# A change to a kernel

A Trainium2 kernel in Tile. Each change is traced through the code before it is run; then its result is given, and at the end why.

## The inputs

From the reference program:

~~~python
D_MODEL = 1024
BATCH = 1
SEQ = 1024
DEPTH = 2
GRID_W = 64
CTX_LEN = 256
N_EVEN = (DEPTH + 1) // 2
N_ODD = DEPTH // 2
EPS = 1e-6
ROPE_THETA = 10000.0
Q_BLOCK = 128
MOD_STD = 0.5
D_RNN = D_MODEL // 2
LRU_BLOCKS = 8
LRU_BS = D_RNN // LRU_BLOCKS
LRU_CONV_W = 4
LRU_PAD = (1, 2)
RG_C = 8.0
LRU_A_MIN = 0.9
LRU_A_MAX = 0.999
MLA_HEADS = 8
MLA_NOPE = 64
MLA_ROPE = 32
MLA_V = (D_MODEL - D_RNN) // MLA_HEADS
MLA_Q_RANK = 3 * D_MODEL // 8
MLA_KV_RANK = D_MODEL // 4
IN_AB = 2 * D_RNN + MLA_Q_RANK + MLA_KV_RANK + MLA_ROPE
DIFF_HEADS = 8
DIFF_DH = D_MODEL // (2 * DIFF_HEADS)
IN_C = 3 * D_MODEL
D_FF = 2816
FFN_CONV_W = 3
FFN_PAD = (1, 1)
kernel_name = 'hybrid_rglru_mla_diffattn_convffn_dit'
~~~

The reference program's inputs, by name, type and shape:

~~~text
x: float32 [1, 1024, 1024]
c: float32 [1, 1024]
ctx: float32 [1, 256, 1024]
c_ctx: float32 [1024]
w_mod: float32 [2, 1024, 6144]
b_mod: float32 [2, 6144]
g_norm1: float32 [2, 1024]
g_norm2: float32 [2, 1024]
w_in_ab: float32 [1, 1024, 1696]
lru_conv_w: float32 [1, 4, 512]
lru_conv_b: float32 [1, 512]
lru_gate_w: float32 [1, 2, 2, 8, 64, 64]
lru_gate_b: float32 [1, 2, 2, 512]
lru_lambda: float32 [1, 2, 512]
mla_g_q: float32 [1, 384]
mla_g_kv: float32 [1, 256]
mla_w_uq: float32 [1, 384, 768]
mla_w_ukv: float32 [1, 256, 1024]
mla_gq_nope: float32 [1, 64]
mla_gk_nope: float32 [1, 64]
mla_gq_rope: float32 [1, 32]
mla_gk_rope: float32 [1, 32]
w_out_ab: float32 [1, 1024, 1024]
w_in_c: float32 [1, 1024, 3072]
diff_gq: float32 [1, 64]
diff_gk: float32 [1, 64]
diff_lam: float32 [1, 4, 64]
diff_g_out: float32 [1, 128]
w_out_c: float32 [1, 1024, 1024]
ffn_w_up: float32 [2, 1024, 5632]
ffn_conv_w: float32 [2, 3, 2816]
ffn_conv_b: float32 [2, 2816]
ffn_w_down: float32 [2, 2816, 1024]
~~~

## The kernel

This version passes the check below. Parts that the changes do not touch are left out, as marked.

~~~python
import math
from contextlib import ExitStack
import numpy as np
import concourse.bass as bass
import concourse.bacc as bacc
import concourse.tile as tile
from concourse import mybir
from concourse.masks import make_identity
from concourse.bass_utils import run_bass_kernel_spmd
F32 = mybir.dt.float32
F32R = mybir.dt.float32r
AF = mybir.ActivationFunctionType
ALU = mybir.AluOpType
AX = mybir.AxisListType
MUL, ADD, SUB = ALU.mult, ALU.add, ALU.subtract
P = 128
D = 1024
KT = D // P
SEQ, CTX = 1024, 256
NTX, NTC = SEQ // P, CTX // P
NT = NTX + NTC
TOK = SEQ + CTX
EPS = 1e-6
DFF = 2816
NF = DFF // P
# ... lines 26 to 33 left out
for _name, _w in (
    ("c", 8), ("cc", 8), ("g1", 16), ("g2", 16), ("lcw", 16), ("lcb", 4),
    ("lgb", 16), ("lam", 8), ("gq", 3), ("gkv", 2), ("gqn", 1), ("gkn", 1),
    ("gout", 1), ("fcw", 2 * 3 * NF), ("fcb", 2 * NF),
# ... lines 38 to 41 left out
class K:
    def __init__(self, tc, io):
        self.tc, self.nc, self.io = tc, tc.nc, io
    def sb(self, stack, name, **kw):
        return stack.enter_context(self.tc.tile_pool(name=name, bufs=1, reuse_waits="tile", **kw))
    def ps(self, stack, name):
        return self.sb(stack, name, space=bass.MemoryType.PSUM)
    def round_to(self, eng, out, x):
        nc = self.nc
        if eng == "p":
            nc.gpsimd.tensor_scalar(out, x, 1.0, 1.0, op0=MUL, op1=MUL)
        elif eng == "a":
            nc.scalar.copy(out, x)
        else:
            nc.vector.tensor_copy(out, x)
# ... lines 57 to 63 stand in the diff
        pool = pool or self.W
        hi = pool.tile([P, 1024], F32R, tag="wh", bufs=bufs, name="wh")
        lo = pool.tile([P, 1024], F32R, tag="wl", bufs=bufs, name="wl")
        self.round_to(heng, hi[:, :n], raw[:, :n])
        self.rest(leng, lo[:, :n], raw[:, :n], hi[:, :n])
        return hi, lo
    def mm3(self, out, a, b, start, stop):
        mm = self.nc.tensor.matmul
        mm(out, a[0], b[0], start=start, stop=False)
        mm(out, a[1], b[0], start=False, stop=False)
        mm(out, a[0], b[1], start=False, stop=stop)
    def rstd(self, pool, ms, n, p=P):
# ... lines 76 to 81 left out
        nc.vector.tensor_scalar(t[:p, :n], t[:p, :n], -0.5, 1.5, op0=MUL, op1=ADD)
# ... lines 83 to 88 left out
    def mod_chunk_pe(self, l, ch):
        nc, io = self.nc, self.io
        ps = self.PS.tile([P, 2, 512], F32, tag="p2", bufs=4, name="modps")
        brow = self.S.tile([1, 512], F32, tag="brow", bufs=1, name="brow")
        nc.sync.dma_start(brow, io["b_mod"][l:l + 1, ch * 512:(ch + 1) * 512])
        for u in range(4):
            raw = self.W.tile([P, 1024], F32, tag="wr", bufs=3, name="wr")
            nc.sync.dma_start(raw, io["w_mod"][l, ch, u])
            for kk in range(2):
                nc.tensor.matmul(ps[0:2, 0, :], self.sc[:, 2 * u + kk, :], raw[:, kk * 512:(kk + 1) * 512],
# ... lines 99 to 111 left out
    def mod_chunk_dve(self, pool, l, ch, nctx):
        nc, io = self.nc, self.io
        acc = [pool.tile([P, 512], F32, tag=f"macc{c}", bufs=1, name="macc") for c in range(nctx)]
        for c in range(nctx):
            nc.gpsimd.memset(acc[c], 0.0)
            nc.sync.dma_start(acc[c][0:1, :], io["b_mod"][l:l + 1, ch * 512:(ch + 1) * 512])
        for u in range(4):
            raw = self.W.tile([P, 1024], F32, tag="wr", bufs=3, name="wr")
            nc.sync.dma_start(raw, io["w_mod"][l, ch, u])
            for kk in range(2):
                for c in range(nctx):
                    nc.vector.scalar_tensor_tensor(acc[c], raw[:, kk * 512:(kk + 1) * 512],
                                                   self.sc[:, 2 * u + kk, c:c + 1], acc[c], op0=MUL, op1=ADD)
        which = ch // 2
        ps = self.PS.tile([P, 2, 512], F32, tag="p2", bufs=4, name="modps")
# ... lines 127 to 137 left out
    def mod_finish(self, l, half, c):
        a = self.C.tile([P, 8], F32, tag=f"A{l}{half}{c}", name="A")
        b = self.C.tile([P, 8], F32, tag=f"B{l}{half}{c}", name="B")
        o = 24 * half
        self.nc.vector.scalar_tensor_tensor(a, self.mcol[l][:, o + 8:o + 16, c], 1.0,
                                            self.col("g1" if half == 0 else "g2", 8 * l, 8), op0=ADD, op1=MUL)
        self.nc.vector.tensor_copy(b, self.mcol[l][:, o:o + 8, c])
        return a, b
    def ga(self, pool, l, half, c, tag):
# ... lines 147 to 171 stand in the diff
        def t(nm):
            return S.tile([P, 8], F32, tag="lp_" + nm, name=nm)
        ng, e, z, z2, s = t("ng"), t("e"), t("z"), t("z2"), t("s")
        nc.vector.tensor_scalar(ng, lam, -1.0, None, op0=MUL)
        nc.vector.tensor_tensor(e, lam, ng, op=ALU.min)
        nc.scalar.activation(e, e, AF.Exp)
        nc.vector.tensor_scalar(z, e, 2.0, None, op0=ADD)
# ... lines 179 to 183 left out
        for k in range(n - 2, 0, -2):
            nc.vector.tensor_mul(s, s, z2)
            nc.vector.tensor_scalar(s, s, 1.0 / k, None, op0=ADD)
        nc.vector.tensor_mul(s, s, z)
        nc.vector.tensor_scalar(ng, ng, 0.0, None, op0=ALU.max)
        nc.vector.scalar_tensor_tensor(s, s, 2.0, ng, op0=MUL, op1=ADD)
# ... lines 190 to 193 left out
    def lru(self, L, f, xr, gel):
        nc = self.nc
        xc = L.tile([P, TOK], F32, tag="xc", name="xc")
        nc.vector.tensor_scalar(xc, xr, self.col("lcw", 4 * f + 1), self.col("lcb", f), op0=MUL, op1=ADD)
        for tap, sh in ((0, -1), (2, 1), (3, 2)):
            for s, e in ((0, SEQ), (SEQ, TOK)):
                o0, o1 = (s - sh, e) if sh < 0 else (s, e - sh)
                nc.vector.scalar_tensor_tensor(xc[:, o0:o1], xr[:, o0 + sh:o1 + sh], self.col("lcw", 4 * f + tap),
                                               xc[:, o0:o1], op0=MUL, op1=ADD)
        xh = L.tile([P, TOK], F32R, tag="xh", name="xh")
        xl = L.tile([P, TOK], F32R, tag="xl", name="xl")
        self.round_to("p", xh, xc)
        self.rest("v", xl, xc, xh)
        gh, gl = self.unit(self.io["gate_w"][f])
        H = []
        for d in range(2):
            gates = []
            for g in range(2):
                out = L.tile([P, TOK], F32, tag=f"gate{g}", bufs=2 if g == 0 else 1, name="gate")
                gs = slice((2 * d + g) * P, (2 * d + g + 1) * P)
                w = (gh[:, gs], gl[:, gs])
                pa = self.PS.tile([P, 2, 512], F32, tag="p2", bufs=4, name="gpa")
                pb = self.PS.tile([P, 2, 512], F32, tag="p2", bufs=4, name="gpb")
                for o, c0, n in ((pa[:, 0, :], 0, 512), (pa[:, 1, :], 512, 512), (pb[:, 0, :256], 1024, 256)):
                    self.mm3(o, w, (xh[:, c0:c0 + n], xl[:, c0:c0 + n]), True, True)
                b = self.col("lgb", (2 * d + g) * 4 + f)
                nc.scalar.activation(out[:, 0:SEQ], pa.rearrange("p a b -> p (a b)"), AF.Sigmoid, bias=b)
                nc.scalar.activation(out[:, SEQ:TOK], pb[:, 0, :256], AF.Sigmoid, bias=b)
# ... lines 222 to 224 left out
            a = L.tile([P, TOK], F32, tag="a", name="a")
# ... lines 226 to 229 left out
            nc.vector.scalar_tensor_tensor(r, a, 1.0, r, op0=ADD, op1=MUL)
            nc.vector.tensor_mul(i, i, r)
            h = L.tile([P, TOK], F32, tag=f"h{d}", name="h")
            if d == 0:
                nc.vector.tensor_tensor_scan(h[:, SEQ:], a[:, SEQ:], i[:, SEQ:], 0.0, MUL, ADD)
# ... lines 235 to 244 left out
    def rope(self, pool, src, Ct, St, dst, H, half, eng):
# ... lines 246 to 250 left out
        eng.tensor_tensor(A, src, Ct.unsqueeze(1).to_broadcast(bc), op=MUL)
        eng.tensor_tensor(B, src, St.unsqueeze(1).to_broadcast(bc), op=MUL)
        def hv(t, i):
            return t.rearrange("p h (x y n) -> p h x y n", x=2, y=2)[:, :, :, i, :]
        for x in range(2):
# ... lines 256 to 258 left out
            eng.tensor_tensor(ax(dst, 1), ax(A, 1), ax(B, 0), op=ADD)
    def evacT(self, hi, lo, ps, scale):
        nc = self.nc
        if scale is None:
            nc.scalar.copy(hi, ps)
            self.rest("v", lo, ps, hi)
        else:
            nc.scalar.activation(hi, ps, AF.Copy, scale=scale)
            nc.vector.scalar_tensor_tensor(lo, ps, scale, hi.bitcast(F32), op0=MUL, op1=SUB)
    def layer0_front(self):
        nc, io, tc = self.nc, self.io, self.tc
        with ExitStack() as st:
            U = self.sb(st, "u0")
            uh = U.tile([P, KT, TOK], F32R, name="uh")
            ul = U.tile([P, KT, TOK], F32R, name="ul")
            with ExitStack() as st2:
                F = self.sb(st2, "front0")
                for ch in (2, 3, 0, 1):
                    self.mod_chunk_pe(0, ch)
                AB = [self.mod_finish(0, 0, c) for c in range(2)]
                for t in range(NT):
                    xt = F.tile([P, D], F32, tag="x", bufs=3, name="x")
                    nc.scalar.dma_start(xt, self.h0(t))
                    self.normT(F, xt, AB[t >= NTX], uh, ul, t * P)
            self.lru_prep()
            with ExitStack() as st2:
                L = self.sb(st2, "lru")
                def proj(f):
                    w = self.unit(io["w_in_fm"][f])
                    pa = self.PS.tile([P, 2, 512], F32, tag="p2", bufs=4, name="xpa")
                    pb = self.PS.tile([P, 2, 512], F32, tag="p2", bufs=4, name="xpb")
                    for o, c0, n in ((pa[:, 0, :], 0, 512), (pa[:, 1, :], 512, 512), (pb[:, 0, :256], 1024, 256)):
                        for k in range(KT):
                            self.mm3(o, [x[:, k * P:(k + 1) * P] for x in w],
                                     (uh[:, k, c0:c0 + n], ul[:, k, c0:c0 + n]), k == 0, k == KT - 1)
                    return pa.rearrange("p a b -> p (a b)"), pb[:, 0, :256]
                for f in range(4):
                    pa, pb = proj(f)
                    xr = L.tile([P, TOK], F32, tag="xr", name="xr")
                    nc.scalar.copy(xr[:, :SEQ], pa)
                    nc.scalar.copy(xr[:, SEQ:], pb)
                    pa, pb = proj(4 + f)
                    gel = L.tile([P, TOK], F32, tag="gel", bufs=2, name="gel")
                    nc.scalar.activation(gel[:, :SEQ], pa, AF.Gelu_apprx_tanh)
                    nc.scalar.activation(gel[:, SEQ:], pb, AF.Gelu_apprx_tanh)
                    self.lru(L, f, xr, gel)
                for wname, c0, n, per in (("w_in_q", 0, 384, 2), ("w_in_kv", 384, 288, 3)):
                    us = []
                    for u in range((KT + per - 1) // per):
                        kn = min(per, KT - u * per)
                        us.append(self.unit(io[wname][u][:, :kn * n]))
                    for t in range(NT):
                        ps = self.PS.tile([P, 2, 512], F32, tag="p2", bufs=4, name="latp")
                        for k in range(KT):
                            w = us[k // per]
                            o = (k % per) * n
                            self.mm3(ps[:, 0, :n], (uh[:, k, t * P:(t + 1) * P], ul[:, k, t * P:(t + 1) * P]),
                                     [x[:, o:o + n] for x in w], k == 0, k == KT - 1)
                        lt = L.tile([P, 384], F32, tag="lat", bufs=2, name="lat")
                        nc.scalar.copy(lt[:, :n], ps[:, 0, :n])
                        nc.sync.dma_start(self.lat_d[t * P:(t + 1) * P, c0:c0 + n], lt[:, :n])
    def mla_up(self):
        nc, io = self.nc, self.io
# ... lines 322 to 328 stand in the diff
            cos = M.tile([P, NTX, 32], F32, tag="cos", name="cos")
            sin = M.tile([P, NTX, 32], F32, tag="sin", name="sin")
            nc.sync.dma_start(cos, io["rope_mla"][0])
            nc.sync.dma_start(sin, io["rope_mla"][1])
            for nm in ("mla_gq_rope", "mla_gk_rope"):
                g = M.tile([P, 32], F32, tag="g" + nm, name="g")
                nc.sync.dma_start(g, io[nm].to_broadcast([P, 32]))
                C = M.tile([P, NTX, 32], F32, tag="C" + nm, name="Ct")
                Sn = M.tile([P, NTX, 32], F32, tag="S" + nm, name="St")
                nc.vector.tensor_mul(C, cos, g.unsqueeze(1).to_broadcast([P, NTX, 32]))
                nc.vector.tensor_mul(Sn, sin, g.unsqueeze(1).to_broadcast([P, NTX, 32]))
                tabs[nm] = (g, C, Sn)
            def post(t, pv, nope_out, rope_in, r, nm, H, rope_out):
                g, C, Sn = tabs[nm]
                if t < NTX:
# ... lines 344 to 346 left out
            for t in range(NT):
                lat = M.tile([P, 672], F32, tag="lat", bufs=3, name="lat")
                nc.sync.dma_start(lat, self.lat_d[t * P:(t + 1) * P, :])
                sq = M.tile([P, 1024], F32, tag="sq", bufs=2, name="sq")
                ss = M.tile([P, 3], F32, tag="ss3", bufs=2, name="ss3")
                for j, (c0, n) in enumerate(((0, 384), (384, 256), (640, 32))):
                    nc.scalar.activation(sq[:, :n], lat[:, c0:c0 + n], AF.Square, accum_out=ss[:, j:j + 1])
                    nc.vector.tensor_scalar(ss[:, j:j + 1], ss[:, j:j + 1], 1.0 / n, EPS, op0=MUL, op1=ADD)
                r3 = self.rstd(M, ss, 3)
                for j, (c0, n) in enumerate(((0, 384), (384, 256), (640, 32))):
                    nc.vector.tensor_scalar(lat[:, c0:c0 + n], lat[:, c0:c0 + n], r3[:, j:j + 1], None, op0=MUL)
                ps = self.PS.tile([P, 2, 512], F32, tag="p2", bufs=4, name="latT")
                psv = ps.rearrange("p a (b c) -> p (a b) c", c=P)
# ... lines 360 to 362 left out
                for k in range(5):
                    g = self.col("gq", k) if k < 3 else self.col("gkv", k - 3)
                    nc.tensor.transpose(psv[:, k, :], lat[:, k * P:(k + 1) * P], self.ident)
                    nc.vector.tensor_scalar(lv[:, k, :], psv[:, k, :], g, None, op0=MUL)
                nc.scalar.copy(lh, lv)
                self.rest("v", ll, lv, lh)
                pq = self.PS.tile([P, 2, 512], F32, tag="p2", bufs=4, name="pq")
                for b in range(2):
                    for k in range(3):
                        self.mm3(pq[:, b, :384], (lh[:, k, :], ll[:, k, :]),
                                 [x[:, b * 384:(b + 1) * 384] for x in uq[k]], k == 0, k == 2)
                pk = self.PS.tile([P, 2, 512], F32, tag="p2", bufs=4, name="pk")
                for b in range(2):
                    for k in range(2):
                        self.mm3(pk[:, b, :], (lh[:, 3 + k, :], ll[:, 3 + k, :]),
                                 [x[:, b * 512:(b + 1) * 512] for x in ukv[k]], k == 0, k == 1)
                ms = M.tile([P, 24], F32, tag="ms", bufs=2, name="ms")
                s4 = sq[:, :768].rearrange("p (a b) -> p a b", a=2)
                nc.scalar.activation(s4, pq[:, :, :384], AF.Square)
# ... lines 382 to 386 left out
                nc.scalar.activation(sq2, kv4[:, :, 0:64], AF.Square)
                nc.vector.reduce_sum(ms[:, 16:24], sq2, axis=AX.X)
                nc.vector.tensor_scalar(ms[:, 0:8], ms[:, 0:8], 1.0 / 64, EPS, op0=MUL, op1=ADD)
                nc.vector.tensor_scalar(ms[:, 8:16], ms[:, 8:16], 1.0 / 32, EPS, op0=MUL, op1=ADD)
# ... lines 391 to 416 left out
    def headsT(self, M, x, scale, dst, t):
        nc = self.nc
        ps = self.PS.tile([P, 2, 512], F32, tag="p2", bufs=4, name="hT")
        psv = ps.rearrange("p a (b c) -> p (a b) c", c=P)
# ... lines 421 to 425 left out
    def mla_attn(self):
        nc, tc = self.nc, self.tc
        with ExitStack() as st:
            A = self.sb(st, "att0")
            PS = self.ps(st, "att0p")
# ... lines 431 to 439 left out
            def emit(op, p):
# ... lines 441 to 443 left out
                ncol = nk * P
# ... lines 445 to 454 left out
                if op == "o":
                    os = A.tile([P, 256], F32, tag="os", bufs=2, name="os")
                    nc.scalar.copy(os, X["po"][:, :256])
# ... lines 458 to 462 left out
                Y = units.setdefault((p, i), {})
                if op[0] == "S":
                    j = "abc".index(op[1])
                    c0 = 512 * j
                    n = min(512, ncol - c0)
                    if j == 0:
                        Y["S"] = PS.tile([P, 1536], F32, tag="S", bufs=2, name="S")
                    if n > 0:
                        b0 = k0 * P + c0
                        q, k = heads[h]["q"], heads[h]["k"]
                        self.mm3(Y["S"][:, c0:c0 + n], [q[:, x, t * P:(t + 1) * P] for x in range(2)],
                                 [k[:, x, b0:b0 + n] for x in range(2)], True, True)
                elif op[0] == "m":
                    Y["m"] = A.tile([P, 1], F32, tag="m", bufs=4, name="m")
                    nc.vector.tensor_reduce(Y["m"], Y["S"][:, :ncol], axis=AX.X, op=ALU.max, negate=True)
                elif op[0] == "e":
                    Y["p"] = A.tile([P, TOK], F32, tag="p", bufs=4, name="p")
                    Y["s"] = A.tile([P, 1], F32, tag="s", bufs=4, name="s")
                    nc.scalar.activation(Y["p"][:, :ncol], Y["S"][:, :ncol], AF.Exp, bias=Y["m"], accum_out=Y["s"])
# ... lines 482 to 484 left out
                elif op[0] == "n":
                    nc.gpsimd.tensor_scalar(Y["p"][:, :ncol], Y["p"][:, :ncol], Y["r"], 1.0, op0=MUL, op1=MUL)
                else:
# ... lines 488 to 491 left out
                    if op[0] == "T":
                        Y["T", g] = PS.tile([P, 512], F32, tag="tp", bufs=2, name="tp")
# ... lines 494 to 497 left out
                    if "wh" not in X:
                        X["wh"] = A.tile([P, NT, 256], F32R, tag="wh", bufs=2, name="wh")
                        X["wl"] = A.tile([P, NT, 256], F32R, tag="wl", bufs=2, name="wl")
                    src = Y["T", g][:, :n * P].rearrange("p (a b) -> p a b", b=P)
                    at = (slice(None), slice(4 * g, 4 * g + n), slice(i * P, (i + 1) * P))
                    if op[0] == "h":
                        nc.scalar.copy(X["wh"][at], src)
                    else:
                        self.rest("v", X["wl"][at], src, X["wh"][at])
# ... lines 507 to 509 left out
                self.pipeline(ORDER0, 40, 5, {1: "k", 2: "q", 3: "v"}, load, emit)
    def pipeline(self, order, npair, per, loads, load, emit):
        order = [(op, int(lag)) for op, lag in (x.split(":") for x in order.split())]
        for step in range(npair + max(lag for _, lag in order)):
            h, i = divmod(step, per)
            if i in loads and h + 1 < npair // per:
                load(h + 1, loads[i])
# ... lines 517 to 587 stand in the diff
                    for f in range(f0, f0 + gn):
                        wa = self.unit(io["ffn_up"][l, f])
                        wg = self.unit(io["ffn_up"][l, NF + f])
                        pg = self.PS.tile([P, 2, 512], F32, tag="p2", bufs=4, name="pg")
                        pa = self.PS.tile([P, 2, 512], F32, tag="p2", bufs=4, name="pa")
                        pcs = {}
                        for ps, w, n in ((pg, wg, ncol), (pa, wa, ntok)):
                            pcs[id(ps)] = pieces(n)
# ... lines 596 to 602 stand in the diff
                        where = []
                        for s0, sn, left, right in segs:
                            if left:
                                nc.vector.tensor_copy(g[:, o - 1:o], keep[:, f:f + 1])
                            else:
                                nc.vector.memset(g[:, o - 1:o], 0.0)
                            where.append((o, src, sn))
                            take = sn + (1 if right else 0)
                            for b, (c0, m) in enumerate(pieces(ncol)):
                                lo, hi = max(c0, src), min(c0 + m, src + take)
                                if lo < hi:
                                    nc.scalar.copy(g[:, o + lo - src:o + hi - src], pg[:, b, lo - c0:hi - c0])
# ... lines 615 to 617 left out
                            src += sn
                        if not halo:
                            nc.vector.memset(g[:, o - 1:o], 0.0)
                        gc = F.tile([P, 644], F32, tag="gc", bufs=2, name="gc")
                        cw = [self.col("fcw", (l * 3 + j) * NF + f) for j in range(3)]
                        m = tot - 2
                        nc.vector.tensor_scalar(gc[:, 1:1 + m], g[:, 1:1 + m], cw[1], self.col("fcb", l * NF + f),
                                                op0=MUL, op1=ADD)
# ... lines 626 to 633 stand in the diff
                                lo, hi = max(c0, src), min(c0 + m, src + sn)
                                if lo < hi:
                                    nc.vector.tensor_mul(hv[:, lo:hi], gc[:, o + lo - src:o + hi - src],
                                                         pa[:, b, lo - c0:hi - c0])
# ... lines 638 to 651 stand in the diff
                            nc.sync.dma_start(dst(t0), hts[i])
# ... lines 653 to 660 stand in the diff
            U = self.sb(st, "u1")
            uh = U.tile([P, KT, TOK], F32R, name="uh")
            ul = U.tile([P, KT, TOK], F32R, name="ul")
# ... lines 664 to 670 stand in the diff
            with ExitStack() as st2:
                M = self.sb(st2, "proj1")
                tabs = {}
                cos = M.tile([P, NTX, 64], F32, tag="cos", name="cos")
                sin = M.tile([P, NTX, 64], F32, tag="sin", name="sin")
                def table(nm):
                    nc.sync.dma_start(cos, io["rope_diff"][0])
                    nc.sync.dma_start(sin, io["rope_diff"][1])
                    g = M.tile([P, 64], F32, tag="g", name="g")
                    nc.sync.dma_start(g, io[nm].to_broadcast([P, 64]))
                    if nm == "diff_gq":
                        nc.vector.tensor_scalar(g, g, 64 ** -0.5, None, op0=MUL)
                    gb = g.unsqueeze(1).to_broadcast([P, NTX, 64])
                    nc.vector.tensor_mul(cos, cos, gb)
                    nc.vector.tensor_mul(sin, sin, gb)
                    return g
                for blk in (4, 5, 2, 3, 0, 1):
                    if blk == 2:
                        g = table("diff_gk")
                    if blk == 0:
# ... lines 691 to 697 stand in the diff
                            o = (k % 2) * 512
                            self.mm3(ps[:, 0, :], (uh[:, k, t * P:(t + 1) * P], ul[:, k, t * P:(t + 1) * P]),
                                     [x[:, o:o + 512] for x in us[k // 2]], k == 0, k == KT - 1)
                        row = slice(t * P, (t + 1) * P)
                        half = slice((blk % 2) * 512, (blk % 2 + 1) * 512)
                        if blk >= 4:
                            vst = M.tile([P, 512], F32, tag="vst", bufs=2, name="vst")
                            nc.scalar.copy(vst, ps[:, 0, :])
                            nc.sync.dma_start(self.dv_d[row, half], vst)
                            continue
                        sq = M.tile([P, 8, 64], F32, tag="sq", bufs=1, name="sq")
                        p3 = ps[:, 0, :].rearrange("p (h d) -> p h d", d=64)
                        nc.scalar.activation(sq, p3, AF.Square)
                        ms = M.tile([P, 8], F32, tag="ms", bufs=2, name="ms")
                        nc.vector.reduce_sum(ms, sq, axis=AX.X)
                        nc.vector.tensor_scalar(ms, ms, 1.0 / 64, EPS, op0=MUL, op1=ADD)
# ... lines 714 to 717 left out
                        if t < NTX:
# ... lines 719 to 726 left out
                        hs = slice(4 * (blk % 2), 4 * (blk % 2) + 4)
                        for x in range(2):
                            for m in range(2):
                                dst = self.dk_d[:, hs, x, m, row] if blk >= 2 else self.dq_d[x, :, hs, m, row]
                                nc.sync.dma_start(dst, o[64 * m:64 * m + 64, x].bitcast(F32))
    def lam_prep(self):
        nc, S = self.nc, self.S
        raw = self.W.tile([P, 1024], F32, tag="wr", bufs=3, name="lv")
        nc.sync.dma_start(raw[:, 0:256], self.io["diff_lam"].to_broadcast([P, 256]))
        lv = raw[:, 0:256].rearrange("p (a b) -> p a b", b=64)
        pr = raw[:, 256:384].rearrange("p (a b) -> p a b", b=64)
# ... lines 738 to 743 left out
        nc.vector.tensor_scalar(self.nlam, self.nlam, -LAM_INIT, None, op0=ADD)
        self.gout = self.C.tile([P, 1], F32, tag="gouts", name="gouts")
        nc.vector.tensor_scalar(self.gout, self.col("gout"), 1.0 - LAM_INIT, None, op0=MUL)
    def diff_attn(self):
        nc, tc = self.nc, self.tc
        with ExitStack() as st:
            A = self.sb(st, "att1")
            PS = self.ps(st, "att1p")
            s0 = A.tile([P, 8, NTX], F32, tag="s0", name="s0")
            heads, units = {}, {}
            def load(h, what):
                H = heads.setdefault(h, {})
                if what == "k":
                    H["k"] = A.tile([P, 2, 2, TOK], F32R, tag="k", bufs=2, name="k")
# ... lines 758 to 765 left out
            def emit(op, p):
# ... lines 767 to 769 left out
                Y = units.setdefault((p, i), {})
                if op[0] == "S":
                    m, j = int(op[1]), "abc".index(op[2])
                    c0, n = 512 * j, min(512, TOK - 512 * j)
# ... lines 774 to 778 left out
                elif op[0] == "m":
                    m = int(op[1])
                    Y["m", m] = A.tile([P, 1], F32, tag=f"m{m}", bufs=4, name="m")
                    nc.vector.tensor_reduce(Y["m", m], Y["S", m][:, :TOK], axis=AX.X, op=ALU.max, negate=True)
                elif op[0] == "e":
                    m = int(op[1])
                    Y["p", m] = A.tile([P, TOK], F32, tag=f"p{m}", bufs=4 - m, name="p")
                    if m:
                        Y["s"] = A.tile([P, 1], F32, tag="s", bufs=4, name="s")
                    nc.scalar.activation(Y["p", m], Y["S", m][:, :TOK], AF.Exp, bias=Y["m", m],
                                         accum_out=Y["s"] if m else s0[:, h, t:t + 1])
# ... lines 790 to 796 left out
                elif op[:2] == "pb":
                    nc.gpsimd.tensor_tensor(Y["p", 0], Y["p", 0], Y["p", 1], op=ADD)
                elif op[0] == "T":
                    g = int(op[1])
                    Y["T", g] = PS.tile([P, 512], F32, tag="tp", bufs=2, name="tp")
                    for k in range(min(4, NT - 4 * g)):
                        nc.tensor.transpose(Y["T", g][:, k * P:(k + 1) * P],
                                            Y["p", 0][:, (4 * g + k) * P:(4 * g + k + 1) * P], self.ident)
                elif op[0] == "h":
                    g = int(op[1])
                    n = min(4, NT - 4 * g)
                    if "w" not in Y:
                        Y["w"] = A.tile([P, TOK], F32, tag="w", bufs=4, name="w")
                    c = slice(4 * g * P, (4 * g + n) * P)
                    nc.scalar.copy(Y["w"][:, c], Y["T", g][:, :n * P])
                elif op[0] == "V":
                    j = int(op[1])
                    if j == 0:
                        Y["po"] = PS.tile([P, 512], F32, tag="tp", bufs=2, name="po")
                    for k in range(5 * j, 5 * j + 5):
                        nc.tensor.matmul(Y["po"][:, :P], Y["w"][:, k * P:(k + 1) * P], heads[h]["v"][:, k, :],
                                         start=(k == 0), stop=(k == NT - 1))
                else:
                    os = A.tile([P, P], F32, tag="os", bufs=2, name="os")
                    nc.scalar.copy(os, Y["po"][:, :P])
# ... lines 822 to 828 left out
    def yT1(self, O, t):
        nc = self.nc
        o = O.tile([P, 8, P], F32, tag="yr", bufs=2, name="yr")
        nc.sync.dma_start(o, self.do_d[t * P:(t + 1) * P, :].rearrange("p (h d) -> p h d", d=P))
        sq = O.tile([P, 8, P], F32, tag="ysq", bufs=1, name="ysq")
        nc.scalar.activation(sq, o, AF.Square)
        ms = O.tile([P, 8], F32, tag="yms", bufs=2, name="yms")
        nc.vector.reduce_sum(ms, sq, axis=AX.X)
        nc.vector.scalar_tensor_tensor(ms, ms, 1.0 / P, self.es0[:, t, :], op0=MUL, op1=ADD)
        r = self.rstd(O, ms, 8)
        nc.vector.tensor_mul(o, o, r.unsqueeze(2).to_broadcast([P, 8, P]))
        ps = self.PS.tile([P, 2, 512], F32, tag="p2", bufs=4, name="otp")
        psv = ps.rearrange("p a (b c) -> p (a b) c", c=P)
        for k in range(KT):
            nc.tensor.transpose(psv[:, k, :], o[:, k, :], self.ident)
# ... lines 844 to 850 stand in the diff
            self.C = self.sb(st, "const")
            self.S = self.sb(st, "small")
            self.W = self.sb(st, "weights")
# ... lines 854 to 862 stand in the diff
            self.ident = C.tile([P, P], F32, name="ident")
            make_identity(nc, self.ident)
            self.ones = C.tile([P, 2], F32, name="ones")
            nc.vector.memset(self.ones, 1.0)
            self.mhalf = C.tile([P, 16], F32, name="mhalf")
            nc.vector.memset(self.mhalf, -0.5)
            self.cols = C.tile([P, NCOL], F32, name="cols")
            nc.sync.dma_start(self.cols, io["cols"])
            self.mcol = [C.tile([P, 48, 2], F32, tag=f"mcol{l}", name="mcol") for l in range(2)]
            self.es0 = C.tile([P, NTX, 8], F32, name="es0")
            self.sc = C.tile([P, KT, 2], F32, name="sc")
            for c, nm in enumerate(("c", "cc")):
                v = self.col(nm, 0, 8)
# ... lines 876 to 882 stand in the diff
                self.layer0_front()
                if stop > 1:
                    self.mla_up()
            if stop <= 1:
                return
# ... lines 888 to 904 stand in the diff
    def colv(v):
        return np.asarray(v).reshape(-1, P).T
    f = np.float32
    o = {"x": c(i["x"][0]), "ctx": c(i["ctx"][0]), "b_mod": c(i["b_mod"])}
    wm = i["w_mod"].reshape(2, 4, 2, P, 12, 512)
    o["w_mod"] = c(wm.transpose(0, 4, 1, 3, 2, 5).reshape(2, 12, 4, P, 1024))
    w = i["w_in_ab"][0].reshape(KT, P, -1)
    o["w_in_fm"] = c(w[:, :, :1024].reshape(KT, P, 8, P).transpose(2, 1, 0, 3).reshape(8, P, 1024))
# ... lines 913 to 921 left out
    o["w_ukv"] = c(i["mla_w_ukv"][0].reshape(2, P, 1024))
    o["w_out_ab"] = c(i["w_out_ab"][0])
    o["w_out_c"] = c(i["w_out_c"][0])
    o["w_in_c"] = c(i["w_in_c"][0].reshape(4, 2, P, 6, 512).transpose(3, 0, 2, 1, 4).reshape(6, 4, P, 1024))
    o["ffn_up"] = c(i["ffn_w_up"].reshape(2, KT, P, 2 * NF, P).transpose(0, 3, 2, 1, 4).reshape(2, 2 * NF, P, 1024))
    o["ffn_down"] = c(i["ffn_w_down"])
# ... lines 928 to 940 left out
    rows = SEQ // 64
    row = np.repeat(np.arange(rows, dtype=f), 64)
    cl = np.tile(np.arange(64, dtype=f), rows)
    for nm, rot in (("rope_mla", 32), ("rope_diff", 64)):
# ... lines 945 to 949 left out
        o[nm] = c(tab.reshape(2, NTX, P, rot).transpose(0, 2, 1, 3))
    return o
def kernel(**inputs):
    arrays = layout({k: np.asarray(v) for k, v in inputs.items()})
    nc = bacc.Bacc("TRN2", target_bir_lowering=False, num_devices=1)
    io = {k: nc.dram_tensor(k, v.shape, F32, kind="ExternalInput").ap() for k, v in arrays.items()}
    io["out"] = nc.dram_tensor("out_0_dram", (1, SEQ, D), F32, kind="ExternalOutput").ap()
    with tile.TileContext(nc, schedule_with_timeline_sim=True) as tc:
        K(tc, io).build()
    r = run_bass_kernel_spmd(nc, [arrays], core_ids=[0])
    return r.results[0]["out_0_dram"]
~~~

## The check

Each version is built for the chip and then run in the instruction-level simulator with its race detector on. The run must end, and the outputs must be finite and agree with the reference within bounds. A version can fail by a data race, a semaphore race, a deadlock, NaN or inf, wrong values, a read of memory that it has not written, or a refusal by the build. The simulator fills memory that was never written with NaN and refuses most reads of bytes that still belong to an earlier tile. Tile gives a tile its slot at its first write; tiles of one tag take their slots in the order in which the code first writes them, while other ready work may be reordered; a deadlock over slots is found when the kernel is built.

## Change 1, to the kernel above

~~~diff
--- before.py
+++ after.py
@@ -57,7 +57,7 @@
     def rest(self, eng, out, x, hi):
         e = self.nc.gpsimd if eng == "p" else self.nc.vector
         e.tensor_tensor(out, x, hi.bitcast(F32), op=SUB)
-    def unit(self, src, pool=None, bufs=5, heng="p", leng="v"):
+    def unit(self, src, pool=None, bufs=4, heng="p", leng="v"):
         n = src.shape[-1]
         raw = self.W.tile([P, 1024], F32, tag="wr", bufs=3, name="wr")
         self.nc.sync.dma_start(raw[:, :n], src)
@@ -147,25 +147,27 @@
         t = pool.tile([P, D], F32, tag=tag, name="ga")
         self.nc.sync.dma_start(t, self.garow[l, half, c].to_broadcast([P, D]))
         return t
-    def normT(self, pool, xt, AB, uh, ul, c0, n=P, inplace=True, bufs=(1, 2)):
+    def normV(self, pool, xt, AB, v, n=P, out=None):
         nc = self.nc
         A, B = AB
-        xn = pool.tile([P, D], F32, tag="xn", bufs=bufs[0], name="xn")
+        xn = xt if out is None else out
+        ps = self.PS.tile([P, 2, 512], F32, tag="p2", bufs=4, name="ntp")
+        psv = ps.rearrange("p a (b c) -> p (a b) c", c=P)
         ss = pool.tile([P, 1], F32, tag="ss", bufs=4, name="ss")
-        nc.scalar.activation(xn[:n], xt[:n], AF.Square, accum_out=ss[:n])
+        nc.scalar.activation(ps.rearrange("p a b -> p (a b)")[:n], xt[:n], AF.Square, accum_out=ss[:n])
         nc.vector.tensor_scalar(ss[:n], ss[:n], 1.0 / D, EPS, op0=MUL, op1=ADD)
         r = self.rstd(pool, ss[:n], 1, p=n)
-        if inplace:
-            xn = xt
         nc.vector.tensor_scalar(xn[:n], xt[:n], r, None, op0=MUL)
-        ps = self.PS.tile([P, 2, 512], F32, tag="p2", bufs=4, name="ntp")
-        psv = ps.rearrange("p a (b c) -> p (a b) c", c=P)
-        v = pool.tile([P, KT, P], F32, tag="v", bufs=bufs[1], name="v")
         for k in range(KT):
             nc.tensor.transpose(psv[:, k, :n], xn[:n, k * P:(k + 1) * P], self.ident[:n, :n])
             nc.vector.tensor_scalar(v[:, k, :n], psv[:, k, :n], A[:, k:k + 1], B[:, k:k + 1], op0=MUL, op1=ADD)
-        nc.scalar.copy(uh[:, :, c0:c0 + n], v[:, :, :n])
-        self.rest("v", ul[:, :, c0:c0 + n], v[:, :, :n], uh[:, :, c0:c0 + n])
+    def normT(self, pool, xt, AB, uh, ul, c0):
+        v = pool.tile([P, KT, P], F32, tag="v", bufs=2, name="v")
+        self.normV(pool, xt, AB, v)
+        self.split(v, uh[:, :, c0:c0 + P], ul[:, :, c0:c0 + P])
+    def split(self, x, hi, lo):
+        self.nc.scalar.copy(hi, x)
+        self.rest("v", lo, x, hi)
     def lru_prep(self):
         nc, S = self.nc, self.S
         lam = self.col("lam", 0, 8)
@@ -322,7 +324,7 @@
         with ExitStack() as st:
             M = self.sb(st, "mla")
             uq = [self.unit(io["w_uq"][k]) for k in range(3)]
-            ukv = [self.unit(io["w_ukv"][k]) for k in range(2)]
+            ukv = [self.unit(io["w_ukv"][k], pool=M, bufs=2) for k in range(2)]
             qcol = M.tile([P, 1], F32, tag="qcol", name="qcol")
             nc.vector.tensor_scalar(qcol, self.col("gqn"), 96 ** -0.5, None, op0=MUL)
             tabs = {}
@@ -517,71 +519,73 @@
             for op, lag in order:
                 if 0 <= step - lag < npair:
                     emit(op, step - lag)
-    def out_proj(self, l, w_name, tiles, get_yT):
+    def out_proj(self, l, w_name, tiles, get_yT, ntok):
         nc, io = self.nc, self.io
         with ExitStack() as st:
             O = self.sb(st, f"out{l}")
-            us = [self.unit(io[w_name][k * P:(k + 1) * P, :], pool=None if k < 5 else O, bufs=5 if k < 5 else 3)
-                  for k in range(KT)]
+            us = [self.unit(io[w_name][k * P:(k + 1) * P, :], pool=None if k < 4 else O) for k in range(KT)]
             gas = [self.ga(O, l, 0, c, f"ga{c}") for c in range(2 if l == 0 else 1)]
             for t in tiles:
-                yh, yl = get_yT(O, t)
+                y = get_yT(O, t)
                 xt = O.tile([P, D], F32, tag="x", bufs=2, name="x")
                 nc.sync.dma_start(xt, (self.h0 if l == 0 else self.h1)(t))
                 ps = self.PS.tile([P, 2, 512], F32, tag="p2", bufs=4, name="ops")
                 for b in range(2):
                     for k in range(KT):
-                        self.mm3(ps[:, b, :], (yh[:, k, :], yl[:, k, :]),
-                                 [x[:, b * 512:(b + 1) * 512] for x in us[k]], k == 0, k == KT - 1)
+                        self.mm3(ps[:, b, :], y[k], [x[:, b * 512:(b + 1) * 512] for x in us[k]], k == 0, k == KT - 1)
                 tmp = O.tile([P, D], F32, tag="tmp", bufs=2, name="tmp")
                 nc.vector.tensor_mul(tmp, ps.rearrange("p a b -> p (a b)"), gas[t >= NTX])
                 nc.gpsimd.tensor_tensor(tmp, tmp, xt, op=ADD)
-                nc.sync.dma_start(self.hm_d[t * P:(t + 1) * P, :], tmp)
+                nc.sync.dma_start(self.hm_d[t], tmp)
+                n = min(P, ntok + 2 - t * P)
+                if n > 0:
+                    xn = O.tile([P, D], F32, tag="xn", bufs=2, name="xn")
+                    self.normV(O, tmp, self.AB2[0], self.vT[:, :, t * P:t * P + n], n, xn)
     def yT0(self, O, t):
         nc = self.nc
         c = slice(t * P, (t + 1) * P)
-        raw = O.tile([P, KT, P], F32, tag="yr", bufs=2, name="yr")
-        nc.sync.dma_start(raw[:, 0:4, :], self.y_d.rearrange("k p t -> p k t")[:, :, c])
+        raw = [O.tile([P, 4, P], F32, tag=f"yr{j}", bufs=2, name="yr") for j in range(2)]
+        nc.sync.dma_start(raw[0], self.y_d.rearrange("k p t -> p k t")[:, :, c])
         part = O.tile([P, 2, 4, P], F32, tag="yp", bufs=2, name="yp")
         nc.sync.dma_start(part, self.yb_d.rearrange("j p s k t -> (j p) s k t")[:, :, :, c])
-        nc.gpsimd.tensor_tensor(raw[:, 4:8, :], part[:, 0], part[:, 1], op=ADD)
-        h = O.tile([P, KT, P], F32R, tag="yh", bufs=2, name="yh")
-        l = O.tile([P, KT, P], F32R, tag="yl", bufs=2, name="yl")
-        nc.scalar.copy(h, raw)
-        self.rest("v", l, raw, h)
-        return h, l
-    def ffn(self, l, chunks, dst, mod_fn=None):
+        nc.gpsimd.tensor_tensor(raw[1], part[:, 0], part[:, 1], op=ADD)
+        y = []
+        for j in range(2):
+            h = O.tile([P, 4, P], F32R, tag=f"yh{j}", bufs=2, name="yh")
+            l = O.tile([P, 4, P], F32R, tag=f"yl{j}", bufs=2, name="yl")
+            self.split(raw[j], h, l)
+            y += [(h[:, k, :], l[:, k, :]) for k in range(4)]
+        return y
+    def ffn(self, l, chunks, dst, mod_fn=None, after=None):
         nc, io = self.nc, self.io
         with ExitStack() as st:
             F = self.sb(st, f"ffn{l}")
-            AB = [self.mod_finish(l, 1, c) for c in range(2 if l == 0 else 1)]
+            AB = self.AB2
             gas = [self.ga(F, l, 1, c, f"ga{c}") for c in range(2 if l == 0 else 1)]
             keep = F.tile([P, NF], F32, tag="keep", name="keep")
             mods = list(mod_fn or [])
-            for segs in chunks:
+            todo = []
+            for ci, segs in enumerate(chunks):
                 ntok = sum(s[1] for s in segs)
                 halo = any(s[3] for s in segs)
                 ncol = ntok + (2 if halo else 0)
-                uh = F.tile([P, KT, 642], F32R, tag="uh", name="uh")
-                ul = F.tile([P, KT, 642], F32R, tag="ul", name="ul")
+                uh = [F.tile([P, 642], F32R, tag=f"uh{k}", name="uh") for k in range(KT)]
+                ul = [F.tile([P, 642], F32R, tag=f"ul{k}", name="ul") for k in range(KT)]
+                for k in range(KT):
+                    self.split(self.vT[:, k, :ncol], uh[k][:, :ncol], ul[k][:, :ncol])
                 toks = [s[0] + i for s in segs for i in range(0, s[1], P)]
                 hts = []
-                for i, t0 in enumerate(toks):
+                for t0 in toks:
                     ht = F.tile([P, D], F32, tag="ht", bufs=5, name="ht")
-                    nc.sync.dma_start(ht, self.hm_d[t0:t0 + P, :])
+                    nc.sync.dma_start(ht, self.hm_d[t0 // P])
                     hts.append(ht)
-                    self.normT(F, ht, AB[t0 >= SEQ], uh, ul, i * P, inplace=False, bufs=(2, 1))
-                if halo:
-                    h2 = F.tile([P, D], F32, tag="xn", bufs=2, name="hx")
-                    t0 = segs[0][0] + segs[0][1]
-                    nc.sync.dma_start(h2[0:2, :], self.hm_d[t0:t0 + 2, :])
-                    self.normT(F, h2, AB[0], uh, ul, ntok, n=2, bufs=(2, 1))
+                todo = after(F, ci) if after else []
                 def pieces(n):
                     if n <= 512:
                         return [(0, n)]
                     a = (n // 2 + 1) // 2 * 2
                     return [(0, a), (a, n - a)]
-                groups = [3, 3, 3, 3, 3, 3, 2, 2]
+                groups = [2] * (NF // 2)
                 f0 = 0
                 for gi, gn in enumerate(groups):
                     hs = []
@@ -596,7 +600,7 @@
                             for b, (c0, m) in enumerate(pieces(n)):
                                 for k in range(KT):
                                     self.mm3(ps[:, b, :m], [x[:, k * P:(k + 1) * P] for x in w],
-                                             (uh[:, k, c0:c0 + m], ul[:, k, c0:c0 + m]), k == 0, k == KT - 1)
+                                             (uh[k][:, c0:c0 + m], ul[k][:, c0:c0 + m]), k == 0, k == KT - 1)
                         g = F.tile([P, 644], F32, tag="g", bufs=2, name="g")
                         tot = ntok + len(segs) + 1
                         o, src = 1, 0
@@ -626,8 +630,8 @@
                         nc.vector.scalar_tensor_tensor(gc[:, 1:1 + m], g[:, 0:m], cw[0], gc[:, 1:1 + m], op0=MUL, op1=ADD)
                         nc.vector.scalar_tensor_tensor(gc[:, 1:1 + m], g[:, 2:2 + m], cw[2], gc[:, 1:1 + m], op0=MUL, op1=ADD)
                         nc.scalar.activation(gc[:, 1:1 + m], gc[:, 1:1 + m], AF.Gelu_apprx_tanh)
-                        hh = F.tile([P, 640], F32R, tag="hh", bufs=5, name="hh")
-                        hl = F.tile([P, 640], F32R, tag="hl", bufs=5, name="hl")
+                        hh = F.tile([P, 640], F32R, tag="hh", bufs=4, name="hh")
+                        hl = F.tile([P, 640], F32R, tag="hl", bufs=4, name="hl")
                         hv = F.tile([P, 640], F32, tag="hv", bufs=1, name="hv")
                         for o, src, sn in where:
                             for b, (c0, m) in enumerate(pieces(ntok)):
@@ -638,14 +642,14 @@
                         nc.scalar.copy(hh[:, :ntok], hv[:, :ntok])
                         self.rest("v", hl[:, :ntok], hv[:, :ntok], hh[:, :ntok])
                         hs.append((hh, hl))
-                    us = [self.unit(io["ffn_down"][l, f * P:(f + 1) * P, :], pool=F, bufs=3) for f in range(f0, f0 + gn)]
+                    us = [self.unit(io["ffn_down"][l, f * P:(f + 1) * P, :], pool=F, bufs=2) for f in range(f0, f0 + gn)]
                     for i, t0 in enumerate(toks):
                         ps = self.PS.tile([P, 2, 512], F32, tag="p2", bufs=4, name="dps")
                         for b in range(2):
                             for k in range(gn):
                                 self.mm3(ps[:, b, :], [x[:, i * P:(i + 1) * P] for x in hs[k]],
                                          [x[:, b * 512:(b + 1) * 512] for x in us[k]], k == 0, k == gn - 1)
-                        tmp = F.tile([P, D], F32, tag="xn", bufs=2, name="dtmp")
+                        tmp = F.tile([P, D], F32, tag="dtmp", bufs=2, name="dtmp")
                         nc.vector.tensor_mul(tmp, ps.rearrange("p a b -> p (a b)"), gas[t0 >= SEQ])
                         nc.gpsimd.tensor_tensor(hts[i], hts[i], tmp, op=ADD)
                         if gi == len(groups) - 1:
@@ -653,8 +657,10 @@
                     f0 += gn
                     if mods:
                         mods.pop(0)(F)
-            while mods:
-                mods.pop(0)(F)
+                    if todo and gi >= 4:
+                        todo.pop(0)()
+                while todo:
+                    todo.pop(0)()
     def layer1_front(self):
         nc, io = self.nc, self.io
         with ExitStack() as st:
@@ -664,7 +670,11 @@
             AB = [self.mod_finish(1, 0, c) for c in range(2)]
             with ExitStack() as st2:
                 F = self.sb(st2, "front1")
-                for t in range(NT):
+                for t in range(5):
+                    v = F.tile([P, KT, P], F32, tag="v", bufs=2, name="v")
+                    nc.sync.dma_start(v, self.v1_d[t])
+                    self.split(v, uh[:, :, t * P:(t + 1) * P], ul[:, :, t * P:(t + 1) * P])
+                for t in range(5, NT):
                     xt = F.tile([P, D], F32, tag="x", bufs=3, name="x")
                     nc.scalar.dma_start(xt, self.h1(t))
                     self.normT(F, xt, AB[t >= NTX], uh, ul, t * P)
@@ -691,7 +701,7 @@
                         cos = M.tile([P, NTX, 64], F32, tag="cos", name="cos")
                         sin = M.tile([P, NTX, 64], F32, tag="sin", name="sin")
                         g = table("diff_gq")
-                    us = [self.unit(io["w_in_c"][blk, u]) for u in range(4)]
+                    us = [self.unit(io["w_in_c"][blk, u], pool=M if blk % 2 else None) for u in range(4)]
                     for t in range(NT if blk >= 2 else NTX):
                         ps = self.PS.tile([P, 2, 512], F32, tag="p2", bufs=4, name="pj")
                         for k in range(KT):
@@ -844,7 +854,7 @@
         h = O.tile([P, KT, P], F32R, tag="yh", bufs=2, name="yh")
         l = O.tile([P, KT, P], F32R, tag="yl", bufs=2, name="yl")
         self.evacT(h, l, psv, self.gout)
-        return h, l
+        return [(h[:, k, :], l[:, k, :]) for k in range(KT)]
     def build(self, stop=99):
         nc, tc, io = self.nc, self.tc, self.io
         with ExitStack() as st:
@@ -854,9 +864,12 @@
             DR = self.sb(st, "scratch", space=bass.MemoryType.DRAM)
             for nm, shape in (("lat_d", (TOK, 672)), ("q_d", (96, 2, 8, TOK)), ("k_d", (96, 2, 8, TOK)),
                               ("v_d", (TOK, 8, P)), ("yb_d", (2, 64, 2, 4, TOK)),
-                              ("y_d", (4, P, TOK)), ("hm_d", (TOK, D)), ("h1_d", (TOK, D)),
+                              ("y_d", (4, P, TOK)),
                               ("dq_d", (2, 64, 8, 2, SEQ)), ("dk_d", (64, 8, 2, 2, TOK)), ("dv_d", (TOK, 1024)), ("do_d", (SEQ, 1024))):
                 setattr(self, nm, DR.tile(list(shape), F32, tag=nm, name=nm))
+            self.hm_d = [DR.tile([P, D], F32, tag=f"hm{t}", name="hm") for t in range(NT)]
+            self.h1_d = [DR.tile([P, D], F32, tag=f"h1{t}", name="h1") for t in range(NT)]
+            self.v1_d = [DR.tile([P, KT, P], F32, tag=f"v1{t}", name="v1") for t in range(5)]
             self.garow = {(l, h, c): DR.tile([1, D], F32, tag=f"ga{l}{h}{c}", name=f"ga{l}{h}{c}")
                           for l in range(2) for h in range(2) for c in range(2)}
             C = self.C
@@ -876,7 +889,7 @@
                 nc.scalar.activation(self.sc[:, :, c], v, AF.Sigmoid)
                 nc.vector.tensor_mul(self.sc[:, :, c], self.sc[:, :, c], v)
             self.h0 = lambda t: io["x"][t * P:(t + 1) * P, :] if t < NTX else io["ctx"][(t - NTX) * P:(t - NTX + 1) * P, :]
-            self.h1 = lambda t: self.h1_d[t * P:(t + 1) * P, :]
+            self.h1 = lambda t: self.h1_d[t]
             out = io["out"]
             with ExitStack() as s2:
                 self.PS = self.ps(s2, "psA")
@@ -888,17 +901,37 @@
             self.mla_attn()
             with ExitStack() as s2:
                 self.PS = self.ps(s2, "psB")
-                self.out_proj(0, "w_out_ab", range(NT), self.yT0)
+                self.vT = self.sb(s2, "vT0").tile([P, KT, 642], F32, name="vT")
+                self.AB2 = [self.mod_finish(0, 1, c) for c in range(2)]
+                self.out_proj(0, "w_out_ab", range(NT), self.yT0, 640)
                 mods = [(lambda F, ch=ch: self.mod_chunk_dve(F, 1, ch, 2 if ch < 4 else 1)) for ch in range(12)]
+                def after(F, ci):
+                    if ci == 0:
+                        return [lambda i=i: self.norm_next(F, self.hm_d[5 + i], self.AB2[i >= 3], i) for i in range(5)]
+                    AB = self.mod_finish(1, 0, 0)
+                    def norm1(i):
+                        self.norm_next(F, self.h1_d[i], AB, i)
+                        nc.sync.dma_start(self.v1_d[i], self.vT[:, :, i * P:(i + 1) * P])
+                    return [lambda i=i: norm1(i) for i in range(5)]
                 self.ffn(0, [[(0, 640, 0, 1)], [(640, 384, 1, 0), (1024, 256, 0, 0)]],
-                         lambda t0: self.h1_d[t0:t0 + P, :], mods)
+                         lambda t0: self.h1_d[t0 // P], mods, after)
+            with ExitStack() as s2:
+                self.PS = self.ps(s2, "psL")
                 self.lam_prep()
                 self.layer1_front()
             self.diff_attn()
             with ExitStack() as s2:
                 self.PS = self.ps(s2, "psC")
-                self.out_proj(1, "w_out_c", range(NTX), self.yT1)
-                self.ffn(1, [[(0, 512, 0, 1)], [(512, 512, 1, 0)]], lambda t0: out[0, t0:t0 + P, :])
+                self.vT = self.sb(s2, "vT1").tile([P, KT, 514], F32, name="vT")
+                self.AB2 = [self.mod_finish(1, 1, 0)]
+                self.out_proj(1, "w_out_c", range(NTX), self.yT1, 512)
+                def after(F, ci):
+                    return [lambda i=i: self.norm_next(F, self.hm_d[4 + i], self.AB2[0], i) for i in range(4)] if ci == 0 else []
+                self.ffn(1, [[(0, 512, 0, 1)], [(512, 512, 1, 0)]], lambda t0: out[0, t0:t0 + P, :], None, after)
+    def norm_next(self, F, src, AB, i):
+        x = F.tile([P, D], F32, tag="x2", bufs=1, name="x2")
+        self.nc.sync.dma_start(x, src)
+        self.normV(F, x, AB, self.vT[:, :, i * P:(i + 1) * P])
 def layout(i):
     def c(a):
         return np.ascontiguousarray(a)
~~~

### Trace

1. Hunks in order.
- `unit`: default `bufs` of "wh"/"wl" goes 5 → 4.
- `normT` becomes `normV`/`normT`/`split`. The Square dump goes to PSUM tile "ntp" (tag p2).
- `mla_up`: `ukv` moves to pool M, `bufs=2`.
- `out_proj`: units 0–3 in W, 4–7 in O. `hm_d` is per tile. It writes `self.vT[:, :, t*P:t*P+n]`.
- `yT0`: two halves, returns a list of pairs.
- `ffn`: `uh`/`ul` per k from `vT`, groups of 2, hh/hl 4, down units 2, tag "dtmp", a `todo` list. The trailing `while mods` loop is removed.
- `layer1_front`: t 0–4 load `v1_d`. Odd `blk` uses pool M.
- `yT1`: returns a list.
- `build`: DRAM tiles, `vT`, `AB2`, `after`, `norm_next`, pool psL.

2. Do four W slots cover the units alive together?
- `w_in_q`: per=2, (8+1)//2 = 4 units, all read at every t, 4 slots.
- `w_in_kv`: (8+2)//3 = 3. Its units take slots as the t=9 matmuls of `w_in_q` finish, and those need nothing later.
- `mla_up`: 3 in W, 2 in M. `out_proj`: 4 in W, 4 in O at the default 4. `w_in_c`: 4 per block in either pool.
- ffn: `wa`, `wg` hold 2. Down units: gn = 2, `bufs=2`. `hs` holds 2 of 4.
- No live set exceeds its slots.

3. `normV`: is the PSUM dump legal? ScalarE writes fp32 over 1024 columns, both banks of "ntp". The Trainium skill, "PSUM — Partial Sum Buffer", allows ScalarE 4-byte writes and says they leave the written-bits alone. Each transpose is a single write, not a continued accumulation. Transpose k reads `xn`, written using `r`, which comes from `ss`, the `accum_out` of the Square. That chain puts the dump before the first transpose. TensorE writes and VectorE reads of `psv` are on one tile, where Tile serialises same-bank pairs. In `out_proj`, `out=xn` leaves `tmp` unmodified for the `hm_d[t]` store.

4. What does `out_proj` put in `vT`? l=0: n = min(128, 642 − 128t) is 128 for t 0–4, 2 for t=5, negative from t=6. Columns 0–641 are written, and chunk 0 reads ncol = 640+2 = 642. All these tiles have t < NTX, so `AB2[0]` is right. l=1: 514 − 512 = 2 at t=4, ncol = 514, the tile's width.

5. Refill for chunk 1. `after(F, 0)` at l=0 normalises `hm_d[5..9]` into columns 0–639. `AB2[i >= 3]` selects context for tiles 8 and 9. Chunk 1 toks are 640, 768, 896, 1024, 1152, i.e. tiles 5–9, with no halo, so ncol = 640. The writes are traced after chunk 0's `split` reads of `vT`, at gi 4–8. At l=1 tiles 4–7 fill columns 0–511 and ncol = 512. The `h1_d[0..4]` read by `norm1` were stored at gi=10 of chunk 0, traced earlier.

6. Do all `mods` run without the trailing loop? NF = 22, so there are 11 groups per chunk and 22 pops for 12 mods. Chunk 0 runs ch 0–10. Chunk 1 runs ch 11 at gi=0. All twelve are emitted.

7. Is `mcol[1]` ready for `mod_finish(1, 0, 0)` in `after(F, 1)`? With o=0 it reads columns 0–15, which by `which = ch // 2` and the order (2, 3, 0, 1) in `layer0_front` belong to ch 0–3, run at gi 0–3 of chunk 0. The writing lines 127–137 are left out. `mod_finish(0, 1, c)` moves before `out_proj`. The lines that issue layer-0 ch 4–11 are not printed. `ga(O, 0, 0, c)` in the old `out_proj` shows only that the gate chunk existed by then, and `mla_attn` has no PSUM free for them (2×3 + 2 = 8 banks).

8. Does the repeated `mod_finish(1, 0, 0)` block? Tags "A100"/"B100" have one slot in C. The first tile's readers are the five `norm1` calls, all traced before `layer1_front` writes the second. The slot is released, and t 5–7 use the new tile, t 8–9 `AB[1]`. `v1_d[0..4]` holds tiles 0–4 with the latent modulation, written by DMA before the load, as tracked DRAM tiles.

9. SBUF in `ffn0`, bytes per partition.
- W: 3×4096 + 8×4096 = 45056. `vT`: 8×642×4 = 20544.
- F: ga 8192; keep 96; uh/ul 16×2592 (2568 padded) = 41472; ht 20480; g and gc 4×2592 = 10368; hh/hl 8×2560 = 20480; hv 2560; down units 16384; dtmp 8192; macc 4096; x2 4096; ss 128. Sum 136544.
- Total 202144, before C, S and `rstd` tiles. The Trainium skill, "SBUF — State Buffer", gives about 208 KiB = 212992 usable.
- Old version: W 53248; F 8192 + 96 + 41088 + 20480 + xn 8192 + v 4096 + 10368 + 25600 + 2560 + 24576 + 4096 + 128 = 149472; total 202720. The new figure is 576 bytes lower, with the unprinted parts common to both.

10. SBUF elsewhere.
- `out0`: units 32768, ga 8192, x/tmp/xn 24576, yr 8192, yp 8192, yh/yl 16384 = 98304; with W and `vT`, 163904.
- `proj1`: U 81920, W 45056, M units 32768, cos/sin 4096, vst 4096, sq 2048 = 169984. Tiles of lines 714–726 are left out. Net growth is 32768 − 8192 = 24576, and 43008 bytes remain for C, S, those tiles and the rest of M. Step 9 bounds C and S near 10 KiB, leaving about 32 KiB.
- `mla`: +16384 − 8192, with U already closed.
- `vT` pools close with `s2`; psB closes before psL opens, 8 banks each.

11. Slot cycles over p2 (4 slots)? In `norm_next` a "ntp" tile is first written by the Square, which reads `x2` only. It is released after eight transposes and eight VectorE reads, which need `AB`, `ss` and the earlier readers of `vT`, none of which wait for a later p2 tile. `pg` and `pa` hold 2 while `dps` waits on `hs`, finished from earlier `pg`/`pa`. Chunk 1's `ht` tiles wait for chunk 0's final stores and `uh{k}` for chunk 0's last matmuls, both earlier in trace order. `x2` with one slot is released by `normV`'s last transpose.

12. Operands. `split` writes F32R from ScalarE and subtracts on VectorE with both inputs starting at partition 0. `y[k]` is a (hi, lo) pair of [P, P]; k 0–3 come from `y_d`, k 4–7 from the summed parts, the old order. The `v1_d` store reads `vT` in contiguous 512-byte runs. The n=2 case uses `ident[:2, :2]` on `xn[:2]`, both written.

13. Weighing. No printed line gives a fault. The riskiest new access is the overwrite of `vT` by `norm_next`, closed by `self.split(self.vT[:, k, :ncol], ...)` being traced before it on the same tile. Residual risks rank as: space in `proj1` or `ffn0` (build refusal), then the unprinted writers of `mcol[0]`. The forecast is a pass.

Verdict before the run: it passes the check (chance of passing: 77 in 100).

### Result

The version passed the check.

## Why change 1 passed

A near version deadlocked:

~~~text
DeadlockException: Deadlock detected!
Tile brow_3813 (needed by I-3814, InstDMACopy from kernel.py::93) is waiting for a slot of tag 'brow' (without tag= or offset=, a tile's tag is its name) of pool 'small' (bufs=1); all of that tag's slots are held by brow_3789.
Tile wh_2314 (needed by I-2316, InstTensorScalarPtr from kernel.py::52) is waiting for a slot of tag 'wh' (without tag= or offset=, a tile's tag is its name) of pool 'weights' (bufs=4); all of that tag's slots are held by wh_2290, wh_2296, wh_2302, wh_2308.
[cut]
~~~

From that version to this one:

~~~diff
--- before.py
+++ after.py
@@ -325,5 +325,5 @@
             M = self.sb(st, "mla")
             uq = [self.unit(io["w_uq"][k]) for k in range(3)]
-            ukv = [self.unit(io["w_ukv"][k]) for k in range(2)]
+            ukv = [self.unit(io["w_ukv"][k], pool=M, bufs=2) for k in range(2)]
             qcol = M.tile([P, 1], F32, tag="qcol", name="qcol")
             nc.vector.tensor_scalar(qcol, self.col("gqn"), 96 ** -0.5, None, op0=MUL)
@@ -702,5 +702,5 @@
                         sin = M.tile([P, NTX, 64], F32, tag="sin", name="sin")
                         g = table("diff_gq")
-                    us = [self.unit(io["w_in_c"][blk, u]) for u in range(4)]
+                    us = [self.unit(io["w_in_c"][blk, u], pool=M if blk % 2 else None) for u in range(4)]
                     for t in range(NT if blk >= 2 else NTX):
                         ps = self.PS.tile([P, 2, 512], F32, tag="p2", bufs=4, name="pj")
~~~

The tightest spot is the cut `bufs=5` → `bufs=4` in `unit`. The deciding rule comes from the code and the message: units of one tag that are all read on every trip of a loop must fit that tag's slots together.

In `mla_up`, `for t in range(NT)` reads `uq[0..2]` for `pq` and `ukv[0..1]` for `pk` on all 10 trips. That is 3 + 2 = 5 live "wh"/"wl" pairs. In the original kernel `bufs=5` covered exactly these five.

The near version kept `self.unit(io["w_ukv"][k])` in pool `weights` with four slots. The fifth unit, `ukv[1]`, needs a slot. The holders release only after their readers at t=9. The `pk` matmuls at t=0 already need `ukv[1]`, and later trips cannot run to t=9 while the `pk` tile of t=0 sits unfinished.

The message fits this: wh_2314 waits on 'wh' of pool 'weights' (bufs=4), held by wh_2290, wh_2296, wh_2302 and wh_2308. The message does not name the call site, but the five numbers step by 6, as five `unit` calls in a row would, and `mla_up` is the only printed place that takes five W units in a row: the holders match `uq[0..2]` and `ukv[0]`, the waiter `ukv[1]`. brow_3813 is likely stalled behind the same cycle. Tile found the deadlock while building, so no program existed.

`pool=M, bufs=2` leaves three units in W and two in M, each within its slots. The other line that differs, `pool=M if blk % 2 else None` for `w_in_c`, does not make this fault: each `blk` reads four units together, which fit four slots in either pool.

On a chip. No chip run of this version is shown, and a pass in the simulator leaves that open.

The trace in hindsight. The forecast was right. Step 2 decided it: "`mla_up`: 3 in W, 2 in M" is the count the near version broke with five units on four slots. The sums 136544, 202144, 149472, 202720, 98304 and 169984 recount correctly.

Step 7 rested on left-out writers of `mcol[0]` and `mcol[1]`. Steps 9 and 10 rested on unprinted C, S, `rstd` and `proj1` tiles. The pass settles the doubts over space in `ffn0` and `proj1` and over `mcol[0]` being written before the moved `mod_finish(0, 1, c)`. Step 13 named the `vT` overwrite as riskiest; the near run points to the "wh" slot count instead.

To carry over. When a change lowers a tag's `bufs`, above all a helper's default, count at every call site the tiles of that pool and tag that are read together across a loop, and compare that number with the new slot count.
